# A change to a kernel

A Trainium2 kernel in Tile. Each change is traced through the code before it is run; then its result is given, and at the end why.

## The inputs

From the reference program:

~~~python
D_MODEL = 1024
BATCH = 1
SEQ = 128
DEPTH = 1
DEC_BATCH = 1
DEC_SEQ = 512
PAST_LEN = 128
GRID_W = 64
N_HEADS = 16
N_KV_HEADS = 4
HEAD_DIM = 64
ATT_WIDTH = N_HEADS * HEAD_DIM
KV_WIDTH = N_KV_HEADS * HEAD_DIM
CONV_WIDTH = D_MODEL
CONV_K = 3
D_FF = 2816
Q_BLOCK = 128
ROPE_THETA = 10000.0
AXIS_DIM = HEAD_DIM // 2
N_ADA = 6
EPS = 1e-6
IN_SPLITS = (ATT_WIDTH, KV_WIDTH, KV_WIDTH, CONV_WIDTH, CONV_WIDTH, CONV_WIDTH, D_MODEL, D_MODEL)
IN_WIDTH = 3 * CONV_WIDTH + ATT_WIDTH + 2 * KV_WIDTH + 2 * D_MODEL
kernel_name = "hybrid_diffusion_prefix_gqa_shortconv_step"
_drawn_inputs = setup_inputs
def setup_inputs(seed: int = 0) -> dict:
    key = jax.random.key(seed)
    ks = jax.random.split(key, 24)
    f32 = jnp.float32
    nrm = lambda k, shape, s: (jax.random.normal(k, shape, f32) * s)
    gain = lambda k, shape: 1.0 + 0.05 * jax.random.normal(k, shape, f32)
    return {
        "x_prompt": nrm(ks[0], (BATCH, SEQ, D_MODEL), 1.0),
        "x_sample": nrm(ks[1], (DEC_BATCH, DEC_SEQ, D_MODEL), 1.0),
        "cache_k": nrm(ks[2], (DEC_BATCH, DEPTH, PAST_LEN, N_KV_HEADS, HEAD_DIM), 1.0),
        "cache_v": nrm(ks[3], (DEC_BATCH, DEPTH, PAST_LEN, N_KV_HEADS, HEAD_DIM), 1.0),
        "c": nrm(ks[4], (DEC_BATCH, D_MODEL), 1.0),
        "c_ctx": nrm(ks[5], (D_MODEL,), 1.0),
        "w_ada": nrm(ks[6], (DEPTH, D_MODEL, N_ADA * D_MODEL), 0.5 * D_MODEL ** -0.5),
        "b_ada": nrm(ks[7], (DEPTH, N_ADA * D_MODEL), 0.01),
        "g_pre1": gain(ks[8], (DEPTH, D_MODEL)),
        "g_post1": gain(ks[9], (DEPTH, D_MODEL)),
        "g_pre2": gain(ks[10], (DEPTH, D_MODEL)),
        "g_post2": gain(ks[11], (DEPTH, D_MODEL)),
        "w_in": nrm(ks[12], (DEPTH, D_MODEL, IN_WIDTH), D_MODEL ** -0.5),
        "q_norm": gain(ks[13], (DEPTH, HEAD_DIM)),
        "k_norm": gain(ks[14], (DEPTH, HEAD_DIM)),
        "w_att_out": nrm(ks[15], (DEPTH, ATT_WIDTH, D_MODEL), ATT_WIDTH ** -0.5),
        "conv_w": nrm(ks[16], (DEPTH, CONV_K, CONV_WIDTH), CONV_K ** -0.5),
        "w_conv_out": nrm(ks[17], (DEPTH, CONV_WIDTH, D_MODEL), CONV_WIDTH ** -0.5),
        "w_o": nrm(ks[18], (DEPTH, D_MODEL, D_MODEL), D_MODEL ** -0.5),
        "w_up": nrm(ks[19], (DEPTH, D_MODEL, 2 * D_FF), D_MODEL ** -0.5),
        "conv_ffn": nrm(ks[20], (DEPTH, CONV_K, 2 * D_FF), CONV_K ** -0.5),
        "w_down": nrm(ks[21], (DEPTH, D_FF, D_MODEL), D_FF ** -0.5),
    }
def setup_inputs(seed=0):
    import zlib
    import numpy as np
    out = dict(_drawn_inputs(seed))
    spreads = {}
    factors = {'cache_k': 8.0,
     'cache_v': 8.0,
     'b_ada': 3.529,
     'g_post1': 3.463,
     'g_pre2': 2.903,
     'g_post2': 3.943,
     'q_norm': 8.0}
    for name, (base, spread) in spreads.items():
        noise = np.random.default_rng([zlib.crc32(name.encode()), seed]).standard_normal(out[name].shape)
        drawn = base * np.exp(spread * noise) if base else spread * noise
        out[name] = __import__('jax').numpy.asarray(drawn.astype(out[name].dtype))
    for name, factor in factors.items():
        out[name] = (out[name] * factor).astype(out[name].dtype)
    return out
~~~

## The kernel

This version passes the check below. Parts that the changes do not touch are left out, as marked.

~~~python
import math
from contextlib import ExitStack
import numpy as np
import concourse.bass as bass
import concourse.tile as tile
from concourse import mybir
from concourse.masks import make_identity
from concourse._compat import with_exitstack
F32 = mybir.dt.float32
F32R = mybir.dt.float32r
AF = mybir.ActivationFunctionType
ALU = mybir.AluOpType
AX = mybir.AxisListType
D = 1024
KT = 8
NCTX = 128
NTOK = 640
NT = 5
HD = 64
NH = 16
NKV = 4
# ... lines 22 to 24 left out
HALF = NCOL // 2
NACT = NCOL - 2
NRING = 4
# ... lines 28 to 31 left out
OFF = 192
BLKS = ((0, 320), (320, 640))
ZB = 4
# ... lines 35 to 53 left out
def trunk_layer(ctx, tc, x_prompt, x_sample, cache_k, cache_v, c, c_ctx, w_ada, b_ada, g_pre1, g_post1, g_pre2,
# ... lines 55 to 57 left out
    V, S, G, PE = nc.vector, nc.scalar, nc.gpsimd, nc.tensor
# ... lines 59 to 68 left out
    wp = ctx.enter_context(tc.tile_pool(name="wp", bufs=3))
    ra = ctx.enter_context(tc.tile_pool(name="ra", bufs=1))
    dp = ctx.enter_context(tc.tile_pool(name="dp", bufs=1, space=bass.MemoryType.DRAM))
    early = ExitStack()
    ps = early.enter_context(tc.tile_pool(name="ps", bufs=3, space=bass.MemoryType.PSUM))
    single = ExitStack()
    psa = single.enter_context(tc.tile_pool(name="psa", bufs=1, side="right", space=bass.MemoryType.PSUM))
# ... lines 76 to 81 left out
    def ps2():
        return ps.tile([128, 1024], F32, tag="s2", name=nm("s2"), bufs=3)
    S1 = [psa.tile([128, 512], F32, name=f"s1{x}") for x in "ab"]
    s1_next = [0]
    def ps1():
        s1_next[0] ^= 1
        return S1[1 - s1_next[0]]
# ... lines 89 to 92 left out
    state = {"next": 0, "raw": [], "cut": [], "limit": 10}
    def raw_tile():
        return wp.tile([128, 1024], F32, tag="raw", name=nm("raw"), bufs=3)
    class Unit:
        def __init__(self, parts, n):
            self.parts, self.n = parts, n
        def at(self, k, c0=0, cols=None):
            a = k * self.n + c0
            return tuple(x[:, a:a + (self.n if cols is None else cols)] for x in self.parts)
    def split(raw, eng):
        n = raw.shape[1]
        hi = wp.tile([128, 1024], F32R, tag="whi", name=nm("whi"), bufs=3)
        lo = wp.tile([128, 1024], F32R, tag="wlo", name=nm("wlo"), bufs=3)
        S.activation(hi[:, :n], raw, AF.Copy)
        eng.tensor_tensor(out=lo[:, :n], in0=raw, in1=hi[:, :n].bitcast(F32), op=ALU.subtract)
        return hi, lo
    def fetch(i):
        while len(state["raw"]) < min(i, len(units), state["limit"]):
            w, k0, nk, c0, n = units[len(state["raw"])]
# ... lines 112 to 115 left out
    def cut_upto(m, eng=V):
        while len(state["cut"]) < min(m, len(units), state["limit"]):
            w, k0, nk, c0, n = units[len(state["cut"])]
            raw = state["raw"][len(state["cut"])]
            state["cut"].append(Unit(split(raw[:, :nk * n], eng), n))
    def next_unit(eng=V):
# ... lines 122 to 126 left out
    def mm3(out, ah, al, bh, bl, start, stop):
        PE.matmul(out, ah, bh, start=start, stop=False)
        PE.matmul(out, ah, bl, start=False, stop=False)
        PE.matmul(out, al, bh, start=False, stop=stop)
    def gemm_block(out, unit, xh, xl, blk):
        b0, b1 = BLKS[blk]
# ... lines 133 to 137 left out
        for blk in range(2):
# ... lines 139 to 157 left out
    UH = region(ra, "r0", [KT, NTOK], F32R, "UH")
    UL = region(ra, "r1", [KT, NTOK], F32R, "UL")
# ... lines 160 to 162 left out
        G.tensor_scalar(out=var, in0=ssq, scalar1=inv, scalar2=EPS, op0=ALU.mult, op1=ALU.add)
        G.tensor_tensor(out=r, in0=var, in1=mhalf[:, :n], op=ALU.pow)
# ... lines 165 to 167 left out
    def ada_mm(out, raw, row=0, start=True, stop=True):
# ... lines 169 to 187 left out
    def ada2_fold(acc):
# ... lines 189 to 191 left out
        for which in range(4):
            src = p[:, 16 * which:16 * which + 16].rearrange("p (f r) -> p r f", r=2)
# ... lines 194 to 206 left out
    gp = gates.enter_context(tc.tile_pool(name="gp", bufs=1, side="right"))
    gate0 = gp.tile([128, NTOK], F32, name="gate0")
    atts = ExitStack()
    kvp_ = atts.enter_context(tc.tile_pool(name="kv", bufs=1))
    fixed = ctx.enter_context(ExitStack())
    fixed.enter_context(tc.manual_schedule(engines={mybir.EngineType.PE, mybir.EngineType.Activation, mybir.EngineType.DVE}))
    with tc.tile_pool(name="pro", bufs=2) as pro, tc.manual_schedule(engines={mybir.EngineType.SP}):
# ... lines 214 to 216 left out
        for _ in range(WARM):
            PE.transpose(wps[:, 0:128], ident, ident)
        def load_rows(srcs, eng):
            rows = pro.tile([72, 128], F32, tag="rows", name=nm("rows"), bufs=2)
# ... lines 221 to 257 left out
        xns, rs, xps, pas, es = {}, {}, {}, {}, {}
# ... lines 259 to 270 left out
        def x_copy(t, hf):
            src = xps[t].rearrange("p (k c) -> p k c", c=128)[:, 4 * hf:4 * hf + 4]
            dst = xT[:, 4 * hf:4 * hf + 4, t * 128:(t + 1) * 128]
# ... lines 274 to 277 left out
        def ada1_mm(g, i):
# ... lines 279 to 282 left out
            for k in range(KT):
                j, raw, m = 32 * (k % 4), araws[g][i * n + k * n // KT], k % (KT // n) * 128 * n
                PE.matmul(out[j:j + 32, :], s32[:, 32 * k + 30:32 * k + 62], raw[:, m:m + 128 * n], start=k < 4, stop=k >= 4,
                          tile_position=(0, j))
# ... lines 287 to 310 left out
        KH = kvp_.tile([128, NKV, NTOK], F32R, name="KH")
        KL = kvp_.tile([128, NKV, NTOK], F32R, name="KL")
# ... lines 313 to 317 left out
        def k_done(t, p):
            p = p.rearrange("p (h c) -> p h c", c=128)
            c0 = 0 if t in (0, 5) else t * 128
# ... lines 321 to 355 left out
        kv01, kv23, kv4a = ps2(), ps2(), ps2()
# ... lines 357 to 365 left out
        for f in range(KT):
            g = {0: 2, 2: 3, 4: 4, 5: 5}.get(f - 1)
# ... lines 368 to 373 left out
            if f == 2:
                nc.sync.dma_start(vd[0:NCTX, :], cache_v.rearrange("t h d -> t (h d)"))
                rows2 = load_rows((g_post1, g_pre2, g_post2, conv_w), nc.sync)
                ck = ckrt[:, 0:512].rearrange("p (h i d) -> p h i d", h=NKV, i=2)
# ... lines 378 to 381 left out
                both = [kvp_.tile([128, 9, HD], F32, name=x) for x in ("tabq", "tabk")]
                gains = [x[:, 8:9, :] for x in both]
                tabs = [x[:, 0:8, :].rearrange("p (t s) d -> p t s d", s=2) for x in both]
                for gain, src in zip(gains, (q_norm, k_norm)):
                    nc.sync.dma_start(gain[:, 0, :], src.broadcast_to((128, HD)))
                ada_loads(4, [XT[:, i, :] for i in (0, 1)])
            fetch(min(f + 5, 10))
            if f == 0:
                ada_loads(3, [XT[:, 4, :]] + [araw_tile() for _ in range(3)])
            kv_mm(f, (0, 1))
            if f + 1 < KT:
                g = {0: 1, 1: 2, 3: 3, 5: 4, 6: 5}.get(f)
# ... lines 394 to 399 left out
            if f == KT - 3:
                V.tensor_scalar(out=gains[0], in0=gains[0], scalar1=HD ** -0.5, scalar2=None, op0=ALU.mult)
                for i in range(2):
                    for a in range(2):
                        V.tensor_tensor(out=tabs[i][:, :, 0, a * 32:a * 32 + 32], in0=rt[:, :, 0, a * 32:a * 32 + 32],
                                        in1=gains[i][:, :, a * 32:a * 32 + 32].broadcast_to((128, 4, 32)), op=ALU.mult)
                        for hf in range(2):
                            d0, s0 = a * 32 + hf * 16, a * 32 + (1 - hf) * 16
                            V.tensor_tensor(out=tabs[i][:, :, 1, d0:d0 + 16], in0=rt[:, :, 1, d0:d0 + 16],
                                            in1=gains[i][:, :, s0:s0 + 16].broadcast_to((128, 4, 16)), op=ALU.mult)
            if f == KT - 2:
                cut_upto(9)
                p = ps1()
                k_turn(5, ck, p)
                k_done(5, p)
                ptr = ps1()
                PE.transpose(ptr[:, 0:48], rows2, ident[0:48, 0:48])
                V.tensor_copy(feat[:, 72:120], ptr[:, 0:48])
                V.tensor_scalar(out=feat[:, F_POST1:F_POST2 + KT], in0=feat[:, F_POST1:F_POST2 + KT], scalar1=D ** 0.5, scalar2=None,
                                op0=ALU.mult)
        state["next"] = KT
    AH = region(ra, "r2", [KT, NTOK], F32R, "AH")
    AL = region(ra, "r3", [KT, NTOK], F32R, "AL")
    with tc.tile_pool(name="att", bufs=2) as at:
        PT = at.tile([128, 6, 2, NTOK], F32, name="PT", bufs=1)
        CT = at.tile([128, 4, 128], F32, name="CT", bufs=1)
        flat = PT.rearrange("p s h c -> p s (h c)")
        VS = flat[:, 5].rearrange("p (t c) -> p t c", t=NT)
        def quads(x):
            return x.rearrange("p k c -> p (k c)").bitcast(F32).rearrange("p (c d) -> p c d", d=HD)
        VR = [quads(x) for x in (AL[:, 4:6], AL[:, 6:8], KH[:, 0:2], KL[:, 0:2])]
        VC = AH[:, 6:8].rearrange("p k c -> p (k c)")[:, 0:1024].bitcast(F32).rearrange("p (c d) -> p c d", d=256)
        def v_load(dst, src):
            for i in range(4):
                nc.sync.dma_start(dst[32 * i:32 * i + 32], src.rearrange("(c a) d -> a c d", a=32))
        def v_group(g):
            v_load(VR[g], vd[0:NTOK, g * HD:(g + 1) * HD])
        def rotate(pz, t, i, out, tm, eng=G):
            z = pz.rearrange("p (h d) -> p h d", d=HD)
            if t == 0:
                V.tensor_tensor(out=out, in0=z, in1=gains[i].broadcast_to((128, 4, HD)), op=ALU.mult)
                return
            z5, t5 = z.rearrange("p h (a s e) -> p h a s e", a=2, s=2), tm.rearrange("p h (a s e) -> p h a s e", a=2, s=2)
            sn = tabs[i][:, t - 1, 1, :].rearrange("p (a s e) -> p a s e", a=2, s=2)
            for hf in range(2):
                V.tensor_tensor(out=t5[:, :, :, hf, :], in0=z5[:, :, :, 1 - hf, :],
                                in1=sn[:, :, hf, :].unsqueeze(1).broadcast_to((128, 4, 2, 16)), op=ALU.mult)
            V.tensor_tensor(out=out, in0=z, in1=tabs[i][:, t - 1:t, 0, :].broadcast_to((128, 4, HD)), op=ALU.mult)
            eng.tensor_tensor(out=out, in0=out, in1=tm, op=ALU.add)
        def squares(pz):
            sq = at.tile([128, 4, HD], F32, tag="z", name=nm("sq"), bufs=ZB)
            S.activation(sq, pz.rearrange("p (h d) -> p h d", d=HD), AF.Square)
            return sq
        def factors(sq, rstd):
            ssq = at.tile([128, 4], F32, tag="ssq", name=nm("ssq"), bufs=NT)
            V.reduce_sum(ssq, sq, axis=AX.X)
            G.tensor_scalar(out=ssq, in0=ssq, scalar1=1.0 / HD, scalar2=EPS, op0=ALU.mult, op1=ALU.add)
            G.tensor_tensor(out=rstd, in0=ssq, in1=mhalf[:, :4], op=ALU.pow)
        QH, QL, rq, qfs = {}, {}, {}, {}
        def q_begin(g):
            rq[g] = at.tile([128, NT, 4], F32, tag="rq", name=nm("rq"), bufs=2)
        def q_room(g, t):
            x = at.tile([128, 2, 2, 128], F32R, tag="Q", name=nm("Q"), bufs=4)
            QH[g, t], QL[g, t] = x[:, 0], x[:, 1]
            return QH[g, t], QL[g, t]
        def q_part(pz, g, t, ks):
            sl = slice(t * 128, (t + 1) * 128)
            for k in ks:
                mm3(pz, UH[:, k, sl], UL[:, k, sl], *state["cut"][KT + 2 * g + k // 4].at(k % 4), k == 0, k == KT - 1)
        def q_rotate(pz, g, t, eng=G):
# ... lines 470 to 475 stand in the diff
                PE.transpose(p[:, i * 128:(i + 1) * 128], qfs[g, t][:, 2 * i:2 * i + 2].rearrange("p h d -> p (h d)"), ident)
            src = p[:, 0:256].rearrange("p (i c) -> p i c", i=2)
            qh, ql = q_room(g, t)
            S.activation(qh, src, AF.Copy)
            def low():
                V.tensor_tensor(out=ql, in0=src, in1=qh.bitcast(F32), op=ALU.subtract)
            return low
        def q_turn_both(g):
            p = ps2()
            return [q_turn(g, t, p[:, 512 * t:512 * t + 512]) for t in range(2)]
        def scores(outs, g, t, pi, kh, kl, ks):
            for n, (kk, q) in enumerate(((kh, QH[g, t]), (kl, QH[g, t]), (kh, QL[g, t]))):
                for h in range(2):
                    rows = slice(64 * h, 64 * h + 64)
                    PE.matmul(outs[h], q[rows, pi, :], kk[rows, g, ks], start=n == 0, stop=n == 2, tile_position=(64 * h, 0))
        q_begin(0)
        next_unit()
        next_unit()
        acc = both[1].rearrange("p a d -> p (a d)")[:, 0:256]
# ... lines 495 to 501 stand in the diff
        def ring_load(upto):
            while at_ring[0] < min(upto, len(ring)):
                kind, i = ring[at_ring[0]]
                if kind == "a":
                    ada2_load(i)
                else:
                    state["limit"] = i + 1
                    fetch(i + 1)
                at_ring[0] += 1
        def ring_used(n):
            at_ring[1] += n
            ring_load(at_ring[1] + 3)
        def ada_use(i, p=None):
            p = ada2_mm(i, p)
            ring_used(2)
            return lambda: ada2_keep(i, p, acc)
        ring_load(3)
        warm = at.tile([128, 1], F32, name="warm", bufs=1)
        S.activation(warm, mhalf[:, 0:1], AF.Exp)
        kds, kfs, rks, sqs, pzs = {}, {}, {}, {}, {}
        def k_rotate(t):
            kf, tm = (flat[:, t, 256 * i:256 * i + 256].rearrange("p (h d) -> p h d", d=HD) for i in range(2))
            kds[t] = flat[:, t, 512:1024].rearrange("p (b s d) -> p b s d", s=2, d=HD)
            kfs[t] = kf
            rks[t] = at.tile([128, 4], F32, tag="rk", name=nm("rk"), bufs=NT)
            rotate(kvp[t][:, 0:256], t, 1, kf, tm, V if t in (1, 3) else G)
        def k_copies(t):
            sqs[t] = squares(kvp[t][:, 0:256])
            S.activation(VS[:, t, :], kvp[t][:, 256:512], AF.Copy)
            r = NTOK if t == 0 else t * 128
            nc.sync.dma_start(vd[r:r + 128, :], VS[:, t, :])
            if t == 0:
                nc.sync.dma_start(new_v.rearrange("t h d -> t (h d)"), VS[:, 0, :])
        def k_factors(t):
            factors(sqs.pop(t), rks[t])
        def k_double(t):
            if t == 1:
                for i in range(2):
                    G.tensor_tensor(out=kds[t][:, :, i, :], in0=kfs[t], in1=rks[t].unsqueeze(2).broadcast_to((128, NKV, HD)), op=ALU.mult)
                return
            for h in range(NKV):
                S.activation(kds[t][:, h], kfs[t][:, h:h + 1, :].broadcast_to((128, 2, HD)), AF.Copy, scale=rks[t][:, h:h + 1])
            if t == 0:
                nc.sync.dma_start(new_k, kds[t][:, :, 0, :])
        def k_into(t):
            p = ps2()[:, 0:512]
            k_turn(t, kds[t], p)
            k_done(t, p)
        def q_first(t):
            pzs[t] = ps1()[:, 0:256]
            q_part(pzs[t], 0, t, range(KT))
        def q_rotate_first(t):
            q_rotate(pzs[t], 0, t, V)
            sqs["q", t] = squares(pzs[t])
        def q_factors(t):
            factors(sqs.pop(("q", t)), rq[0][:, t, :])
        def small(tag, n=1, bufs=4):
            return at.tile([128, n], F32, tag=tag, name=nm(tag), bufs=bufs)
        def cut_hi(i):
# ... lines 561 to 567 stand in the diff
            def __init__(self, g, n=None):
                self.g, self.n, self.ctx = g, n, n is None
                if self.ctx:
                    p = ps2().rearrange("p (h i c) -> p h i c", h=2, c=128)
                    for i in range(2):
                        scores([p[:, h, i, :] for h in range(2)], g, 0, i, KCH, KCL, slice(0, 128))
                    self.sc = p[:, :, 0:2, :].rearrange("p h i c -> p i h c")
                    self.pr, self.sm = self.room([128, 4, 128]), small("smc", 4, 1)
                else:
                    qh, self.pi = n // 4, n % 2
                    self.t = 1 + 2 * qh + (qh ^ (n // 2 % 2))
                    self.slot = n if qh == 0 else (4, 5, 2, 3)[n - 4]
                    both = [ps2(), ps2()]
# ... lines 581 to 610 stand in the diff
        class Values:
# ... lines 612 to 652 stand in the diff
        k_rotate(2)
        k_factors(0)
        k_copies(2)
        k_rotate(4)
        k_factors(2)
        k_copies(4)
        q_rotate_first(0)
        k_rotate(1)
        k_factors(4)
        k_double(0)
        k_copies(1)
        q_first(1)
        k_rotate(3)
        k_factors(1)
        k_copies(3)
        v_load(VC, vd[NTOK:NTOK + NCTX, :])
        v_group(0)
        keep = ada_use(0, ps2())
        p = ps2()[:, 0:512]
        k_turn(0, kds[0], p)
        q_first(2)
# ... lines 674 to 679 stand in the diff
        sqs["q", 1] = squares(pzs[1])
# ... lines 681 to 686 stand in the diff
        q_rotate(pzs[2], 0, 2, V)
        k_into(4)
# ... lines 689 to 696 stand in the diff
        low()
        q_part(pz, 0, 3, range(4, KT))
        last.exps(0)
# ... lines 700 to 809 stand in the diff
        if i >= 2 and len(pools) == 1:
            early.close()
            pools.append(ctx.enter_context(tc.tile_pool(name="pb", bufs=1, space=bass.MemoryType.PSUM)))
        return pools[i >= 2].tile([128, 512], F32, tag=f"b{i}", name=nm(f"b{i}"))
    cut, raws, pair, TT = {}, {}, {}, {}
    def hi_of(key, raw, to=None):
        n = raw.shape[1]
        if to is None:
            to = tuple(wp.tile([128, 1024], F32R, tag=x, name=nm(x), bufs=3)[:, :n] for x in ("whi", "wlo"))
        cut[key] = (raw, *to)
        S.activation(to[0], raw, AF.Copy)
    def lo_of(key):
        raw, hi, lo = cut[key]
        V.tensor_tensor(out=lo, in0=raw, in1=hi.bitcast(F32), op=ALU.subtract)
    def block(out, key, half, right, start, stop):
        _, hi, lo = cut[key]
        wh, wl = (y[:, half * 512:half * 512 + 512] for y in (hi, lo))
        th, tl = TT[right]
        for k in range(4):
            ws = slice(k * 128, (k + 1) * 128)
            for n, (p, q) in enumerate(((wh, th), (wh, tl), (wl, th))):
                PE.matmul(out, p[:, ws], q[:, k, :], start=start and k == 0 and n == 0, stop=stop and k == 3 and n == 2,
                          skip_group_check=True)
    def temp(tag):
        return sm_.tile([128, HALF], F32, tag=tag, name=nm(tag), bufs=1)
    def copied(j, tag, b, n=HALF):
        t = pair[j, tag] = temp(tag)[:, 0:n]
        S.activation(t, pair[j][b], AF.Copy)
    def added(dst, j, tag, b):
        V.tensor_tensor(out=dst, in0=pair[j][b], in1=pair.pop((j, tag)), op=ALU.add)
    def minus(out, a, b):
        V.tensor_tensor(out=out, in0=a, in1=b, op=ALU.subtract)
    def minus_both(out, a, b):
        V.scalar_tensor_tensor(out=out, in0=a, scalar=-1.0, in1=b, op0=ALU.mult, op1=ALU.subtract)
    RIGHT = {"A11": "B11", "A12": "B21", "S2": "T2", "S1": "T1", "S3": "T3", "S4": "B22", "A22": "T4"}
    PLACE = {"A11": (0, 0), "A12": (0, 1), "S1": (1, 0), "S2": (1, 1), "S3": (2, 0), "S4": (2, 1), "A22": (3, 0)}
    HT = NTOK // 2
    WA = rb.tile([128, 4 * NTOK], F32, tag="r7a", name="WA")
    WB = rb.tile([128, 3328], F32, tag="r7b", name="WB")
    MS = WB[:, 2 * NTOK:2 * NTOK + 2048]
    ROWS = [WA[:, i * NTOK:(i + 1) * NTOK] for i in range(4)] + [WB[:, i * NTOK:(i + 1) * NTOK] for i in range(4)]
    for i in range(2):
        for h in range(2):
            TT[f"mB{i + 1}{h + 1}"] = tuple(x[:, 4 * i:4 * i + 4, h * HT:(h + 1) * HT] for x in (UH, UL))
    for name, tag in (("T1", "r5a"), ("T2", "r5b"), ("T3", "r6a"), ("T4", "r6b")):
# ... lines 855 to 859 left out
    def whole(out, name):
        hi, lo = TT["m" + name]
        V.tensor_tensor(out=out, in0=hi.bitcast(F32), in1=lo.bitcast(F32), op=ALU.add)
    def right_of(name, x):
        hi, lo = TT["m" + name]
        S.activation(hi, x, AF.Copy)
        V.tensor_tensor(out=lo, in0=x, in1=hi.bitcast(F32), op=ALU.subtract)
# ... lines 867 to 870 left out
    def plain_gemm(n, hi, lo, xh, xl):
        outs = []
        for h, (b0, b1) in enumerate(BLKS):
            outs.append(bank((2 * n + h) % 8)[:, 0:HT])
            for k in range(KT):
                ws = slice(k * 128, (k + 1) * 128)
                mm3(outs[h], hi[:, ws], lo[:, ws], xh[:, k, b0:b1], xl[:, k, b0:b1], k == 0, k == KT - 1)
# ... lines 878 to 886 left out
    def col_load(key, w, c0):
        raw = raws[key] = raw_tile()
        nc.sync.dma_start(raw.rearrange("p (k c) -> p k c", c=128), w[:, c0:c0 + 128].rearrange("(k p) c -> p k c", p=128))
    def mload(n):
# ... lines 891 to 893 left out
        elif n < 2 * NP + KT:
            col_load(("v", n - 2 * NP), w_conv_out, (n - 2 * NP) * 128)
    def msums(m):
        a1, a2 = raws["m", m, 0], raws["m", m, 1]
        s1, s2, s3, s4 = (MS[:, i * 512:(i + 1) * 512] for i in range(4))
        def add(out, a, b):
            V.tensor_tensor(out=out, in0=a, in1=b, op=ALU.add)
        def both():
            add(s1, a2[:, 0:512], a2[:, 512:1024])
            add(s3, a1[:, 0:512], a2[:, 0:512])
        return both, lambda: add(s2, s1, a1[:, 0:512]), lambda: add(s4, s2, a1[:, 512:1024])
    def mhi(m, part):
        src = {0: raws["m", m, 0], 1: MS[:, 0:1024], 2: MS[:, 1024:2048], 3: raws["m", m, 1][:, 512:1024]}[part]
        hi_of(("m", m, part), src)
# ... lines 908 to 910 left out
    def mix(m, extra):
# ... lines 912 to 914 left out
        def step(x):
            b = 1 if x == "A12" else 2 if x in ("S1", "S4") else 0
            part, half = PLACE[x]
            block(pair["m", m][b], ("m", m, part), half, "m" + RIGHT[x], x in ("A11", "A12", "S1"), True)
        def more(i):
            for f in extra.get(i, ()):
# ... lines 921 to 924 left out
        more(0)
# ... lines 926 to 939 left out
        adds = msums(nxt) if nxt else None
# ... lines 941 to 970 left out
    for j in range(KT):
# ... lines 972 to 978 left out
        elif j == 7:
            adds = msums(0)
# ... lines 981 to 988 left out
        for out, (b0, b1) in zip(outs, BLKS):
# ... lines 990 to 1005 left out
        S.activation(x, x, AF.Sigmoid, scale=sign)
# ... lines 1007 to 1010 left out
    for m, (x, i) in enumerate(PAIRS):
# ... lines 1012 to 1014 left out
        before = PAIRS[m - 1] if m else (None, None)
        e, o = 2 * before[1] if m else 0, 2 * before[1] + 1 if m else 0
        if before[0] in ("GA", "GC"):
# ... lines 1018 to 1023 left out
        elif before[0] == "X":
            c0, c1, y0, y1 = ROWS[:4]
# ... lines 1026 to 1032 left out
        elif before[0] == "B":
            c0, c1, y0, y1, b0, b1 = ROWS[:6]
# ... lines 1035 to 1048 left out
    for j in range(KT):
# ... lines 1050 to 1057 left out
        _, hi, lo = cut["v", j]
        outs = plain_gemm(j + 2, hi, lo, BH, BL)
        sg = ROWS[j]
        for out, (b0, b1) in zip(outs, BLKS):
            times(sg[:, b0:b1], out, sg[:, b0:b1])
        V.tensor_tensor(out=sg, in0=sg, in1=MA[:, j, :], op=ALU.add)
# ... lines 1064 to 1069 left out
    UFS = [x[:, 0:4 * NCOL].rearrange("p (k c) -> p k c", c=NCOL) for x in r7]
# ... lines 1071 to 1085 left out
    def right_hi(name, src, a=0, b=HALF):
        S.activation(TT[name][0][:, :, a:b], QUAD[src][:, :, a:b], AF.Copy)
    def right_lo(name, src, a=0, b=HALF):
        V.tensor_tensor(out=TT[name][1][:, :, a:b], in0=QUAD[src][:, :, a:b], in1=TT[name][0][:, :, a:b].bitcast(F32), op=ALU.subtract)
# ... lines 1090 to 1105 left out
        V.tensor_scalar(out=neg, in0=neg, scalar1=-1.0, scalar2=None, op0=ALU.mult)
# ... lines 1107 to 1110 left out
        G.tensor_scalar(out=ssq[t][:, 0:1], in0=ssq[t][:, 0:1], scalar1=D * EPS, scalar2=None, op0=ALU.add)
    def scaled(t, i):
        cs = slice(i * 512, (i + 1) * 512)
        V.tensor_tensor(out=TX[:, 2 + t % 2, cs], in0=(PA, PB)[i][t], in1=WR[:, 1 if t == 0 else 0, cs], op=ALU.mult)
# ... lines 1115 to 1120 left out
        G.tensor_tensor(out=r, in0=r, in1=mhalf[:, 0:1], op=ALU.pow)
# ... lines 1122 to 1126 left out
        V.scalar_tensor_tensor(out=h, in0=TX[:, 2 + t % 2, :], scalar=roots[t], in1=h, op0=ALU.mult, op1=ALU.add)
# ... lines 1128 to 1132 left out
        V.tensor_scalar(out=TX[:, t % 2, :], in0=WR[:, 2 + t % 3, :], scalar1=roots[t], scalar2=None, op0=ALU.mult)
        if t + 3 < NT:
            row_load(t + 3)
    turned = {}
# ... lines 1137 to 1140 left out
    def modulated(t, hf):
        row = 1 if t == 0 else 0
        c0 = 1 if t == 0 else 2 + t * 128
        for k in range(4):
            f = 4 * hf + k
            dst, src = UFS[hf][:, k, c0:c0 + 128], turned[t, hf][:, k * 128:(k + 1) * 128]
            sc, sh = mod[:, 1, row, f:f + 1], mod[:, 2, row, f:f + 1]
# ... lines 1148 to 1156 left out
    room = {}
# ... lines 1158 to 1178 left out
    def plain_copy(j, tok, i):
        dst = crows(j)[i][:, tok * HALF:(tok + 1) * HALF]
        S.activation(dst, plain_out[j, tok, i], AF.Copy, scale=(1.0, -1.0)[i])
    def sums(j):
        if "s" not in room:
            room["s"] = rb.tile([128, 4, 512], F32, tag="r5b", name="SUM")
        s, r = room["s"], raws[j].rearrange("p i c -> p (i c)")
        a21, a11, a12 = r[:, 0:512], r[:, 1024:1536], r[:, 1536:2048]
        return (lambda: V.tensor_tensor(out=s[:, 0:3:2, :], in0=a21.unsqueeze(1).broadcast_to((128, 2, 512)),
                                        in1=r[:, 512:1536].rearrange("p (i c) -> p i c", i=2), op=ALU.add),
                lambda: V.tensor_tensor(out=s[:, 1, :], in0=s[:, 0, :], in1=a11, op=ALU.add),
                lambda: V.tensor_tensor(out=s[:, 3, :], in0=s[:, 1, :], in1=a12, op=ALU.add))
    def left(j, part):
        r = raws[j].rearrange("p i c -> p (i c)")
        if part in (0, 3):
            return r[:, 1024:2048] if part == 0 else r[:, 512:1024]
        return room["s"][:, 2 * part - 2:2 * part, :].rearrange("p i c -> p (i c)")
    def product(j, x):
        b = 1 if x in ("A12", "S1", "S4") else 0
        part, half = PLACE[x]
        block(pair[j][b], (j, part), half, RIGHT[x], x in ("A11", "A12", "S1"), True)
    def acts(j):
        if "y" not in room:
            room["y"] = region(rb, "r7a", [4, NCOL], F32, "Y")
            room["act"] = [rb.tile([128, NRING, NACT], F32R, tag=f"r6{x}", name=f"ACT{x}") for x in "ab"]
# ... lines 1204 to 1218 left out
        V.tensor_tensor(out=ys[0], in0=ys[0], in1=ys[1], op=ALU.mult)
# ... lines 1220 to 1224 left out
    def act_lo(j, eng=V):
        ys, parts = acts(j)
        eng.tensor_tensor(out=parts[1], in0=ys[0], in1=parts[0].bitcast(F32), op=ALU.subtract)
# ... lines 1228 to 1230 left out
            raw = dn["raw"][q] = raw_tile()
            nc.sync.dma_start(raw.rearrange("p (k c) -> p k c", c=512),
                              w_down[q * 256:(q + 1) * 256, 0:512].rearrange("(k p) c -> p k c", p=128))
    def down_hi(q):
        if "wd" not in room:
            room["wd"] = rb.tile([128, 2, 1024], F32R, tag="r7b", name="WD")
        S.activation(room["wd"][:, 0, :], dn["raw"][q], AF.Copy)
    def down_lo(q, eng=V):
        hi, lo = (room["wd"][:, i, :] for i in range(2))
        eng.tensor_tensor(out=lo, in0=dn["raw"][q], in1=hi.bitcast(F32), op=ALU.subtract)
    def wd_step(pm, t, act, w, start, stop):
        c0 = 0 if t == 0 else 1 + t * 128
        mm3(pm, act[0][:, c0:c0 + 128], act[1][:, c0:c0 + 128], *w, start, stop)
    def down(k, late=False):
# ... lines 1245 to 1251 left out
        for n, (i, h) in enumerate(((0, 0), (0, 1), (1, 0))):
            for t in range(NT):
                c0 = 0 if t == 0 else 1 + t * 128
                PE.matmul(dn["pms"][t], acts(k)[1][i][:, c0:c0 + 128], w[h], start=False, stop=n == 2 and k == NJ - 1)
    def strassen(j):
# ... lines 1257 to 1288 left out
        if nxt:
            adds = sums(nxt)
# ... lines 1291 to 1333 left out
    half = {}
    def half_load(q):
        raw = raws["o", q] = raw_tile()
# ... lines 1337 to 1340 left out
        half[q] = Unit(cut["o", q][1:], 512)
# ... lines 1342 to 1453 left out
    adds = right_sums(0, HALF)
# ... lines 1455 to 1470 left out
    adds = sums(2)
# ... lines 1472 to 1522 left out
        V.tensor_tensor(out=EX[:, t, cs], in0=pm, in1=G2[:, row, cs], op=ALU.mult)
# ... lines 1524 to 1528 left out
        G.tensor_tensor(out=second, in0=second, in1=first, op=ALU.add)
        G.tensor_tensor(out=second, in0=second, in1=mhalf[:, 0:1], op=ALU.pow)
# ... lines 1531 to 1603 left out
def kernel(**inputs):
# ... lines 1605 to 1614 left out
    for name, a in arrays.items():
        args.append(nc.dram_tensor(name, a.shape, _mybir.dt.from_np(a.dtype), kind="ExternalInput").ap())
    for i, (shape, dtype) in enumerate(_OUTS):
        dt = _mybir.dt.from_np(_np.dtype(dtype))
        args.append(nc.dram_tensor(f"out_{i}_dram", shape, dt, kind="ExternalOutput").ap())
# ... lines 1620 to 1623 left out
~~~

## The check

Each version is built for the chip and then run in the instruction-level simulator with its race detector on. The run must end, and the outputs must be finite and agree with the reference within bounds. A version can fail by a data race, a semaphore race, a deadlock, NaN or inf, wrong values, a read of memory that it has not written, or a refusal by the build. The simulator fills memory that was never written with NaN and refuses most reads of bytes that still belong to an earlier tile. Tile gives a tile its slot at its first write; tiles of one tag take their slots in the order in which the code first writes them, while other ready work may be reordered; a deadlock over slots is found when the kernel is built.

## Change 1, to the kernel above

~~~diff
--- before.py
+++ after.py
@@ -470,6 +470,8 @@
             tm = at.tile([128, 4, HD], F32, tag="z", name=nm("zt"), bufs=ZB)
             qf = qfs[g, t] = at.tile([128, 4, HD], F32, tag="qf", name=nm("qf"), bufs=2)
             rotate(pz, t, 0, qf, tm, eng)
+        def q_scale(g, t, eng=G):
+            eng.tensor_tensor(out=qfs[g, t], in0=qfs[g, t], in1=rq[g][:, t, :].unsqueeze(2).broadcast_to((128, 4, HD)), op=ALU.mult)
         def q_turn(g, t, p=None):
             p = ps1() if p is None else p
             for i in range(2):
@@ -495,7 +497,7 @@
         def ada_raws(a, b):
             return [("a", i) for i in range(2 * a, 2 * b)]
         ring = ada_raws(0, 1)
-        order = ["u10", 1, "u11", 2, "u12", 3, 4, "u13", 5, 6, "u14", 7, 8, "u15", 9, 10, "u16", 11, 12, 13, 14, "u17", 15, "u18"]
+        order = ["u10", 1, "u11", 2, "u12", 3, 4, "u13", 5, 6, "u14", 7, 8, "u15", 9, 10, "u16", 11, 12, "u17", 13, 14, "u18", 15]
         for x in order:
             ring += ada_raws(x, x + 1) if isinstance(x, int) else [("u", int(x[1:]))]
         at_ring = [0, 0]
@@ -561,7 +563,7 @@
             raw = state["raw"][i]
             hi, lo = (wp.tile([128, 1024], F32R, tag=x, name=nm(x), bufs=3) for x in ("whi", "wlo"))
             S.activation(hi, raw, AF.Copy)
-            V.tensor_tensor(out=lo, in0=raw, in1=hi.bitcast(F32), op=ALU.subtract)
+            G.tensor_tensor(out=lo, in0=raw, in1=hi.bitcast(F32), op=ALU.subtract)
             state["cut"].append(Unit((hi, lo), units[i][4]))
             ring_used(1)
         class Step:
@@ -581,30 +583,26 @@
                     for b0, b1 in BLKS:
                         scores([x[:, OFF + b0:OFF + b1] for x in both], g, self.t, self.pi, KH, KL, slice(b0, b1))
                     self.sc = [x[:, OFF:OFF + NTOK] for x in both]
-                    self.pr, self.sm = self.room([128, 2, NTOK]), small("sm", 2)
+                    self.pr, self.sm = self.room([128, 2, NTOK]), small("sm", 2, 3)
             def room(self, shape):
                 return at.tile(shape, F32, tag="pr", name=nm("pr"), bufs=2)
             def exps(self, h):
                 if self.ctx:
                     mx = small("mxc", 4, 1)
                     V.tensor_reduce(out=mx.rearrange("p (i h) -> p i h", h=2), in_=self.sc, axis=AX.X, op=ALU.max, negate=True)
-                    V.tensor_tensor(out=mx, in0=mx, in1=rq[self.g][:, 0, :], op=ALU.mult)
                     for i in range(4):
-                        S.activation(self.pr[:, i, :], self.sc[:, i // 2, i % 2, :], AF.Exp, bias=mx[:, i:i + 1],
-                                     scale=rq[self.g][:, 0, i:i + 1], accum_out=self.sm[:, i:i + 1])
+                        S.activation(self.pr[:, i, :], self.sc[:, i // 2, i % 2, :], AF.Exp, bias=mx[:, i:i + 1], accum_out=self.sm[:, i:i + 1])
                     return
-                mx, low = small("mx"), small("mr")
+                mx = small("mx", 1, 2)
                 V.tensor_reduce(out=mx, in_=self.sc[h], axis=AX.X, op=ALU.max, negate=True)
-                rs = rq[self.g][:, self.t, 2 * self.pi + h:2 * self.pi + h + 1]
-                S.activation(low, mx, AF.Copy, scale=rs)
-                S.activation(self.pr[:, h, :], self.sc[h], AF.Exp, bias=low, scale=rs, accum_out=self.sm[:, h:h + 1])
+                S.activation(self.pr[:, h, :], self.sc[h], AF.Exp, bias=mx, accum_out=self.sm[:, h:h + 1])
             def shares(self):
                 V.reciprocal(self.sm, self.sm)
                 if self.ctx:
                     G.tensor_tensor(out=self.pr, in0=self.pr, in1=self.sm.unsqueeze(2).broadcast_to((128, 4, 128)), op=ALU.mult)
                     return
-                for h in range(2):
-                    G.tensor_tensor(out=self.pr[:, h, :], in0=self.pr[:, h, :], in1=self.sm[:, h:h + 1].broadcast_to((128, NTOK)), op=ALU.mult)
+                G.tensor_tensor(out=self.pr[:, 0, :], in0=self.pr[:, 0, :], in1=self.sm[:, 0:1].broadcast_to((128, NTOK)), op=ALU.mult)
+                S.activation(self.pr[:, 1, :], self.pr[:, 1, :], AF.Copy, scale=self.sm[:, 1:2])
             def turned(self):
                 dst = CT.rearrange("p h c -> p (h c)") if self.ctx else flat[:, self.slot]
                 V.transpose(dst, self.pr.rearrange("p h c -> p (h c)"))
@@ -612,41 +610,66 @@
             def __init__(self, g, half):
                 self.g, self.half = g, half
                 self.p = ps2()
-            def out(self, i, h, a, b):
+            def out(self, i, side, a, b):
                 o = 512 * (i % 2) if i < 2 else 0
-                return (self.p if i < 2 else S1[i - 2])[64 * h:64 * h + 64, o + a:o + b]
+                return (self.p if i < 2 else S1[i - 2])[64 * side:64 * side + 64, o + a:o + b]
             def own(self):
-                ct = CT.rearrange("p (i h) (j b) -> p h j i b", h=2, b=32)
+                ct = CT.rearrange("p m (j b) -> p j m b", b=32)
                 for j in range(4):
                     for i in range(4):
                         rows = slice(32 * i, 32 * i + 32)
-                        for h in range(2):
-                            PE.matmul(self.out(i, h, 0, 64), VC[rows, j, self.g * HD:(self.g + 1) * HD], ct[rows, h, j], start=j == 0,
-                                      stop=j == 3, tile_position=(32 * i, 64 * h))
-            def part(self, blocks):
+                        PE.matmul(self.out(i, j % 2, 0, 128), VC[rows, j, self.g * HD:(self.g + 1) * HD], ct[rows, j], start=j < 2,
+                                  stop=j >= 2, tile_position=(32 * i, 64 * (j % 2)))
+            def part(self, pairs):
                 s0 = 2 * self.half
-                for c in blocks:
+                for n in pairs:
                     for i in range(4):
                         rows = slice(32 * i, 32 * i + 32)
-                        for h in range(2):
-                            PE.matmul(self.out(i, h, 64, 192), VR[self.g][rows, c, :], PT[rows, s0:s0 + 4, h, 32 * c:32 * c + 32],
-                                      start=c == 0, stop=c == 19, tile_position=(32 * i, 64 * h))
-            def views(self):
-                a, q, c0 = (64, 2, 384) if self.half else (0, 3, 0)
-                dst = [x[:, 2 * self.g:2 * self.g + 2, c0:c0 + 128 * q].rearrange("p k (q i b) -> p i q k b", q=q, i=4) for x in (AH, AL)]
-                for i in range(2):
-                    yield S1[i][:, a:192].rearrange("p (q k b) -> p q k b", k=2, b=32), [x[:, 2 + i] for x in dst]
-                src = self.p.rearrange("p (e c) -> p e c", e=2)[:, :, a:192].rearrange("p e (q k b) -> p q k e b", k=2, b=32)
-                yield src, [x[:, 0:2].rearrange("p e q k b -> p q k e b") for x in dst]
+                        for c in (2 * n, 2 * n + 1):
+                            PE.matmul(self.out(i, c % 2, 128, 384), VR[self.g][rows, c, :], PT[rows, s0:s0 + 4, :, 32 * c:32 * c + 32],
+                                      start=n == 0, stop=n == 9, tile_position=(32 * i, 64 * (c % 2)))
+            def ends(self):
+                q, c0 = (2, 384) if self.half else (3, 0)
+                return q, [x[:, 2 * self.g:2 * self.g + 2, c0:c0 + 128 * q] for x in (AH, AL)]
+            def rooms(self):
+                a, q = (128, 2) if self.half else (0, 3)
+                w, s0 = 384 - a, 4 if self.half else 0
+                room = PT[:, s0:s0 + 2].rearrange("p s h c -> p (s h c)")
+                odd = room[0:64, 0:4 * w].rearrange("p (i c) -> p i c", i=4)
+                self.all = room[:, 4 * w:6 * w].rearrange("p (k c) -> p k c", k=2)
+                dst = self.all.rearrange("p k (q i b) -> p i q k b", q=q, i=4)
+                both = self.p.rearrange("p (e c) -> p e c", e=2)[:, :, a:384]
+                return a, odd, dst, both
+            def copies(self, i):
+                a, odd, dst, both = self.rooms()
+                if i < 2:
+                    S.activation(odd[:, 2 + i], S1[i][64:128, a:384], AF.Copy)
+                else:
+                    S.activation(odd[:, 0:2], both[64:128], AF.Copy)
+            def adds(self, i):
+                a, odd, dst, both = self.rooms()
+                for h in range(2):
+                    rows = slice(64 * h, 64 * h + 64)
+                    if i < 2:
+                        x, y = (z.rearrange("p (q k h b) -> p h q k b", h=2, k=2, b=32)[:, h] for z in (S1[i][0:64, a:384], odd[:, 2 + i]))
+                        V.tensor_tensor(out=dst[rows, 2 + i], in0=x, in1=y, op=ALU.add)
+                    else:
+                        x, y = (z.rearrange("p e (q k h b) -> p h q k e b", h=2, k=2, b=32)[:, h] for z in (both[0:64], odd[:, 0:2]))
+                        V.tensor_tensor(out=dst[rows, 0:2].rearrange("p e q k b -> p q k e b"), in0=x, in1=y, op=ALU.add)
+            def sums(self):
+                for i in (1, 0, 2):
+                    self.copies(i)
+                for i in (1, 0, 2):
+                    self.adds(i)
             def high(self):
-                for src, (hi, lo) in self.views():
-                    S.activation(hi, src, AF.Copy)
-            def low(self):
-                for src, (hi, lo) in self.views():
-                    V.tensor_tensor(out=lo, in0=src, in1=hi.bitcast(F32), op=ALU.subtract)
-        def gate_part(p, c0, c1, ks):
+                _, (hi, lo) = self.ends()
+                S.activation(hi, self.all, AF.Copy)
+            def low(self, eng=G):
+                _, (hi, lo) = self.ends()
+                eng.tensor_tensor(out=lo, in0=self.all, in1=hi.bitcast(F32), op=ALU.subtract)
+        def gate_part(p, c0, c1, ks, u=16):
             for k in ks:
-                mm3(p, *state["cut"][16].at(k), UH[:, k, c0:c1], UL[:, k, c0:c1], k == 0, k == KT - 1)
+                mm3(p, *state["cut"][u].at(k), UH[:, k, c0:c1], UL[:, k, c0:c1], k == 0, k == KT - 1)
         q_first(0)
         k_rotate(0)
         k_copies(0)
@@ -674,6 +697,7 @@
         k_factors(3)
         q_factors(0)
         keep()
+        q_scale(0, 0)
         q_rotate(pzs[1], 0, 1, V)
         k_double(2)
         k_done(0, p)
@@ -681,6 +705,7 @@
         k_double(4)
         k_double(1)
         q_factors(1)
+        q_scale(0, 1)
         k_into(2)
         for low in q_turn_both(0):
             low()
@@ -689,8 +714,11 @@
         k_double(3)
         sqs["q", 2] = squares(pzs[2])
         pz = ps1()[:, 0:256]
+        other = s1_next[0]
         q_part(pz, 0, 3, range(4))
         last = Step(0)
+        q_factors(2)
+        q_scale(0, 2, V)
         k_into(1)
         k_into(3)
         low = q_turn(0, 2)
@@ -700,110 +728,137 @@
         last.shares()
         v_group(1)
         def third(pz=pz):
-            q_factors(2)
             q_rotate(pz, 0, 3)
             sq = squares(pz)
-            third_after.append(lambda: factors(sq, rq[0][:, 3, :]))
+            third_after.append(lambda: (factors(sq, rq[0][:, 3, :]), q_scale(0, 3)))
         third_after = []
         after = []
-        n_ada, v = 1, None
+        n_ada = 1
         q_begin(1)
-        CUTS = {(0, 1): 10, (0, 2): 11, (0, 6): 12, (1, 1): 13, (1, 6): 14, (2, 1): 15, (2, 6): 16, (3, 6): 17}
-        BLK = {3: 0, 4: 1, 8: 2}
+        CUTS = {(0, 1): 10, (0, 2): 11, (0, 5): 12, (1, 0): 13, (1, 5): 14, (2, 0): 15, (2, 5): 16, (3, 0): 17, (3, 5): 18}
+        TURNS = {0: 2, 2: 4, 4: 3, 5: 5, 7: 6}
+        TF = {2: 3, 4: 4, 5: 5, 7: 6}
+        QS = {2: 3, 3: 5, 4: 6, 7: 7, 8: 9}
+        QF = {1: 4, 3: 5, 4: 6, 7: 7, 8: 9}
+        BLK = {3: 0, 4: 1}
+        ORDER = {0: "A T x0 l F t K s c".split(), 1: "V x0 x1 t s".split(),
+                 2: "c1 c0 c2 A a1 a0 T x0 a2 x1 l Q t H s L K R v".split(), 3: "x0 x1 F t Q s R".split(),
+                 4: "T x0 x1 l F t Q s R".split(), 5: "A T x0 x1 l F t K s c".split(), 6: "V x0 x1 t s".split(),
+                 7: "c1 c0 c2 A a1 a0 T x0 a2 x1 l Q t H s L K R".split(), 8: "x0 x1 F t Q s R".split()}
+        FIRST = {1: "x0 x1 third t Q s R c 3 F".split(), 2: "A T x0 x1 l t K s c".split()}
+        LAST = {3: "x0 x1 F t G s g".split(), 4: "T x0 x1 l F t G s g".split(), 5: "A x0 x1 F t K s c".split(),
+                7: "c1 c0 c2 A a1 a0 x0 a2 x1 t H s L K".split(), 8: "x0 x1 F t s".split()}
+        v, qt, pz, held, low = None, None, None, None, None
         for g in range(NKV):
-            if g and g + 1 < NKV:
+            more = g + 1 < NKV
+            if g and more:
                 q_begin(g + 1)
             for i in range(0 if g else 1, 9):
                 st = Step(g, i - 1 if i else None)
-                more = g + 1 < NKV
-                turn = {0: (g, 2), 3: (g, 3), 4: (g, 4), 5: (g + 1, 0), 8: (g + 1, 1)}.get(i)
-                qt = {0: (g, 4), 3: (g + 1, 0), 4: (g + 1, 1), 5: (g + 1, 2), 8: (g + 1, 3)}.get(i)
-                if (g, i) == (0, 2):
-                    qt = (0, 4)
-                turn, qt = (x if x and x[0] < NKV else None for x in (turn, qt))
-                blk = BLK.get(i) if not more else None
-                low = q_turn(*turn) if turn else None
-                if i == 1 and g:
-                    v = Values(g - 1, 1)
-                    v.part(range(10))
-                elif i == 2 and g:
-                    v.part(range(10, 20))
-                elif i == 6:
-                    v = Values(g, 0)
-                    v.own()
-                    v.part(range(9))
-                elif i == 7:
-                    v.part(range(9, 20))
-                for h in range(1 if st.ctx else 2):
-                    st.exps(h)
-                if low:
-                    low()
-                if (g, i) == (0, 1):
-                    third()
-                last.turned()
-                if qt:
-                    pz = ps1()[:, 0:256]
-                    q_part(pz, *qt, range(KT))
-                if blk is not None:
-                    c0, c1 = 256 * blk, min(256 * blk + 256, NTOK)
-                    pz = ps1()[:, 0:c1 - c0]
-                    gate_part(pz, c0, c1, range(KT))
-                for f in after:
-                    f()
-                after = []
-                keep = None
-                if i in (2, 4, 7) or (i == 0 and g):
-                    keep = ada_use(n_ada, S1[0][:, 256:384] if i == 7 or (i == 2 and g) else None)
-                    n_ada += 1
-                out = v if i == 7 or (i == 2 and g) else None
-                if out:
-                    out.high()
-                st.shares()
-                if out:
-                    out.low()
-                if keep:
-                    keep()
-                if (g, i) in CUTS:
-                    cut_hi(CUTS[g, i])
-                if qt:
-                    q_rotate(pz, *qt)
-                    sq = squares(pz)
-                    after.append(lambda sq=sq, qt=qt: factors(sq, rq[qt[0]][:, qt[1], :]))
-                if (g, i) == (0, 1):
-                    after += third_after
-                if blk is not None:
-                    S.activation(gate0[:, c0:c1], pz, AF.Copy)
-                if (g, i) == (2, 1):
-                    v_group(2)
-                    v_group(3)
-                last = st
+                for x in (FIRST.get(i) if g == 0 and i in FIRST else LAST.get(i) if not more and i in LAST else ORDER[i]):
+                    if x == "T":
+                        turn = (TF if g == 0 else TURNS)[i]
+                        low = q_turn(g + turn // NT, turn % NT, S1[1]) if g + turn // NT < NKV else None
+                    elif x == "l":
+                        if low:
+                            low()
+                    elif x == "A":
+                        keep = ada_use(n_ada, S1[1][:, 384:512])
+                        n_ada += 1
+                    elif x == "K":
+                        keep()
+                    elif x == "V":
+                        if g or i == 6:
+                            v = Values(g if i == 6 else g - 1, int(i != 6))
+                            if i == 6:
+                                v.own()
+                            v.part(range(10))
+                    elif x in ("c0", "c1", "c2"):
+                        if v:
+                            v.copies(int(x[1]))
+                    elif x in ("a0", "a1", "a2"):
+                        if v:
+                            v.adds(int(x[1]))
+                    elif x == "H":
+                        if v:
+                            v.high()
+                    elif x == "L":
+                        if v:
+                            v.low()
+                        v = None
+                    elif x in ("x0", "x1"):
+                        st.exps(int(x[1]))
+                    elif x == "t":
+                        last.turned()
+                        last = None
+                    elif x == "s":
+                        st.shares()
+                        last = st
+                    elif x == "Q":
+                        q = (QF if g == 0 else QS)[i]
+                        qt = (g + q // NT, q % NT) if g + q // NT < NKV else None
+                        if qt:
+                            pz = S1[0 if (g, i) != (0, 1) else other][:, 0:256]
+                            q_part(pz, *qt, range(KT))
+                    elif x == "R":
+                        if qt:
+                            q_rotate(pz, *qt)
+                            held = (squares(pz), qt)
+                    elif x == "F":
+                        if held:
+                            sq, qt = held
+                            factors(sq, rq[qt[0]][:, qt[1], :])
+                            q_scale(*qt)
+                        held, qt = None, None
+                    elif x == "third":
+                        third()
+                    elif x == "3":
+                        third_after[0]()
+                    elif x == "c":
+                        if (g, i) in CUTS:
+                            cut_hi(CUTS[g, i])
+                    elif x == "G":
+                        blk = BLK[i]
+                        pz = S1[0][:, 0:256]
+                        gate_part(pz, 256 * blk, 256 * blk + 256, range(KT))
+                    elif x == "g":
+                        S.activation(gate0[:, 256 * blk:256 * blk + 256], pz, AF.Copy)
+                    elif x == "v":
+                        if g == 2:
+                            v_group(2)
+                            v_group(3)
+                    else:
+                        raise KeyError(x)
         assert 2 * n_ada == 4 * KT and at_ring[0] == len(ring)
         state["limit"], state["next"] = 1 << 20, 18
-        gate1 = ps2()
+        gate1 = ps2()[:, OFF:OFF + NTOK]
         def gate1_part(blk, ks):
             b0, b1 = BLKS[blk]
             for k in ks:
-                mm3(gate1[:, OFF + b0:OFF + b1], *state["cut"][17].at(k), UH[:, k, b0:b1], UL[:, k, b0:b1], k == 0, k == KT - 1)
+                mm3(gate1[:, b0:b1], *state["cut"][17].at(k), UH[:, k, b0:b1], UL[:, k, b0:b1], k == 0, k == KT - 1)
         fetch(20)
+        pz = S1[0][:, 0:128]
+        gate_part(pz, 512, NTOK, range(KT))
+        S.activation(gate0[:, 512:], pz, AF.Copy)
         gate1_part(0, range(KT))
         ada2_fold(acc)
         last.turned()
         S.activation(warm, mhalf[:, 0:1], AF.Sigmoid)
         cut_upto(19)
-        gate1_part(1, range(2))
+        gate1_part(1, range(3))
         v = Values(NKV - 1, 1)
-        for n in range(3):
-            v.part(range(7 * n, min(7 * n + 7, 20)))
-            gate1_part(1, range(2 * n + 2, 2 * n + 4))
+        v.part(range(10))
+        v.sums()
+        gate1_part(1, range(3, KT))
         v.high()
-        v.low()
+        v.low(V)
     atts.close()
     rb = ctx.enter_context(tc.tile_pool(name="rb", bufs=1))
     MA = region(rb, "r4", [KT, NTOK], F32, "MA")
     S.activation(MA[:, KT - 2, :], gate0, AF.Sigmoid)
     gates.close()
     sm_ = ctx.enter_context(tc.tile_pool(name="sm", bufs=2))
-    S.activation(MA[:, KT - 1, :], gate1[:, OFF:OFF + NTOK], AF.Sigmoid)
+    S.activation(MA[:, KT - 1, :], gate1, AF.Sigmoid)
     single.close()
     pools = [ctx.enter_context(tc.tile_pool(name="pa", bufs=1, side="right", space=bass.MemoryType.PSUM))]
     def bank(i):
~~~

### Trace

**Step 1, hunks in order.**
- `q_scale`: new; multiplies `qfs[g, t]` (tag "qf", 2 slots) by `rq[g][:, t, :]`.
- `order`: ring order of `raw` loads, u17 and u18 moved.
- `cut_hi`: the low half moves from DVE to Pool; tags "whi"/"wlo", 3 slots each.
- `Step`: scores arrive scaled; "sm" gets 3 slots, "mx" 2, "mr" goes; one share moves to ACT.
- `Values`: the two column halves now hold even and odd key blocks; columns 0:384 of two `S1` banks and one `ps2`; sums staged in `PT` slots 0:2 or 4:6.
- `gate_part`: unit argument.
- Prologue: `q_scale` calls, `other`, `q_factors(2)` moved.
- Main loop: table driven (`CUTS`, `TURNS`, `TF`, `QS`, `QF`, `ORDER`, `FIRST`, `LAST`).
- Tail: gate0's last block and gate1 views.

**Step 2, does each query get scaled before its turn?**
(0,0) and (0,1) are scaled before `q_turn_both(0)`, and (0,2) before `q_turn(0, 2)`. In i=1 of g=0, "3" scales (0,3) and "F" scales (0,4); they turn at i=2 (`TF[2]=3`) and i=4 (`TF[4]=4`). Later parts are (1,0) at i=3, (1,1) at i=4, (1,2) at i=7, (1,4) at i=8, and (1,3) at g=1, i=2 through `QS[2]=3`. Each "R" is followed by an "F" before the next "R". Turns are 2 at i=0, 4 at i=2, 3 at i=4, then 5 and 6 at i=5 and i=7. Steps need t=1 at i=1,2, t=2 at i=3,4, t=4 at i=5,6 and t=3 at i=7,8, so every turn precedes its scores. "qf" never holds more than two.

**Step 3, "Q" slots (4).**
For g=1 the allocations are (1,0), (1,1), (1,2), (1,4), then (1,3) at i=4. (1,0) was last read by the context scores of i=0, so the fifth finds a free slot. (2,0) at i=5 takes over from (1,1), last read by scores at i=2.

**Step 4, `Values`.**
Own output covers columns 0:128 with `start=j < 2`, `stop=j >= 2`, so each side's group closes before `part` opens columns 128:384. The four row tiles i go to four banks: two of `self.p`, `S1[0]` and `S1[1]`. The PSUM page of the Trainium skill forbids different row tiles in one bank; that does not occur here.
Column order (q k h b) matches `PT[rows, s0:s0+4, :, ...]`, with `CT` supplying (k h b) for q=0. Staging needs 6·384 = 2304 of 2560 columns. It overwrites slots 0 and 1 after `part(range(10))` has read them; slot 0 is next transposed into at i=2 of the next group. "A" in i=7 writes `S1[1][:, 384:512]` while 0:384 still holds values, but a start clears bits, not data. "T" and "Q" overwrite `S1[1]` and `S1[0]` only after "a1" and "a0". This part is sound.

**Step 5, ring count.**
"A" occurs at i=2,5,7 in g=0 and at i=0,2,5,7 in g=1..3: 3+12 = 15, so `n_ada` ends at 16 and 2·16 = 32 = 4·8. Consumption runs u10, 1, u11, 2, u12, 3, 4, u13, 5, 6, u14, and so on to u18, 15, which equals `order`. The assert holds.

**Step 6, is a "whi" slot free at each `cut_hi`?**
Each unit takes one "whi" and one "wlo" of three, so unit n reuses a slot that must come from a finished unit. `q_part` reads `state["cut"][KT + 2 * g + k // 4]`: g=1 reads u10 and u11, g=2 reads u12 and u13, g=3 reads u14 and u15.
- u10 at (0,1): u7 belongs to the key/value GEMM and is done.
- u11 at (0,2): u8 was last read by (0,4) at (0,1). Free.
- u12 at (0,5): u9 was likewise last read at (0,1). Free.
- u13 at (1,0): the holders are u10, u11 and u12. u12 is first read at (1,3). u10 and u11 have one reader still to come: `q_part` for (1,3), which `QS[2]=3` places in g=1, i=2.

So at (1,0) all three slots belong to tiles with reads still to be written in later program text. In the version before, `(1, 1): 13` stood after the last g=1 part, (1,4) at i=0; this change moves the part later and the cut earlier.

**Step 7, can the wait for u13 be met?**
`fixed.enter_context(tc.manual_schedule(engines={... PE, ... Activation, ... DVE}))` holds these three queues to the written order. No printed line closes `fixed` before the attention loop.
ACT in g=1, i=0 ends with "c": `S.activation(hi, raw, AF.Copy)` is u13's first write to "whi". It needs u10, u11 or u12 released. After it on ACT come the exps of i=1.
PE reaches `q_part(pz, 1, 3, range(KT))` in i=2 only after `Step(1, 1)`, whose scores take `both = [ps2(), ps2()]`.
`ps2` has 3 slots. In i=1 `Step(1, 0)` takes two and `Values(0, 1)` takes one. The scores of i=2 therefore need at least one tile of i=1's step, which is released when the DVE maximum and ACT's `AF.Exp` have read it; or `Values`' tile, whose "c2" copy on ACT is in i=2. Two tiles are needed, and every release sits on ACT behind u13's high half.
The cycle is: ACT `hi` of u13 → release of u10 → PE `q_part` (1,3) → PE scores of `Step(1, 1)` → ACT exps of i=1 → ACT `hi` of u13.

**Step 8, is there an escape?**
Could u11 or u12 free a slot instead? u11 is read by the same (1,3) part (k=4..7), and u12 is first read by (2,0) at g=1, i=3, later still. Could Pool's freedom help? Only `lo` moved to Pool; `hi` stays on ACT. No escape remains. The same conflict repeats at (2,0), where u15 needs u12, read until (2,3) at g=2, i=2.

**Step 9, remaining places.**
The gate blocks cover 0:256, 256:512 and 512:640. u18 is cut at (3,5), after u15's last read at g=3, i=2, so `cut_upto(19)` has nothing left. `copies` and `adds` read PSUM on ACT and DVE only; `low` on Pool reads SBUF.

**Step 10, weighing.**
The arithmetic, turn order, bank use and ring order all check. The one fault is the fourth live "whi"/"wlo" tile at g=1, i=0, with every release behind the same ACT instruction. It follows from fixed queue orders, not from timing. Forecast: a deadlock over slots, expected to be found when the kernel is built.

Verdict before the run: it deadlocks (chance of passing: 5 in 100).

### Result

The version deadlocked.

~~~text
DeadlockException: Deadlock detected!
Tile raw_238_1682 (needed by I-1683, InstDMACopy from kernel.py::167) is waiting for a slot of tag 'raw' of pool 'wp' (bufs=3); all of that tag's slots are held by raw_210_1501, raw_231_1654, raw_232_1656.
Tile whi_236_1678 (needed by I-1680, InstActivation from kernel.py::565) is waiting for a slot of tag 'whi' of pool 'wp' (bufs=3); all of that tag's slots are held by whi_148_1081, whi_162_1149, whi_195_1335.
Tile s2_246_1791 (needed by I-1793, InstMatmult from kernel.py::492) is waiting for a slot of tag 's2' of pool 'ps' (bufs=3); all of that tag's slots are held by s2_239_1684, s2_240_1685, s2_243_1700.
If the tiles on a line above must be live at the same time, raise bufs= for their tag or give some of them another tag.
  line 1675, in kernel: with _tile.TileContext(nc, schedule_with_timeline_sim=True) as tc:
~~~

## Trying a fix

Steps 6 and 7 found it: whi_236 is u13's; whi_148, whi_162 and whi_195 are u10, u11, u12. s2_246 and raw_238 wait behind it. Cuts 13, 15 and also 17 must follow the i=2 part, before the i=3 one, with `order` matching.

~~~diff
--- before.py
+++ after.py
@@ -498,5 +498,5 @@
             return [("a", i) for i in range(2 * a, 2 * b)]
         ring = ada_raws(0, 1)
-        order = ["u10", 1, "u11", 2, "u12", 3, 4, "u13", 5, 6, "u14", 7, 8, "u15", 9, 10, "u16", 11, 12, "u17", 13, 14, "u18", 15]
+        order = ["u10", 1, "u11", 2, "u12", 3, 4, 5, "u13", 6, "u14", 7, 8, 9, "u15", 10, "u16", 11, 12, 13, "u17", 14, "u18", 15]
         for x in order:
             ring += ada_raws(x, x + 1) if isinstance(x, int) else [("u", int(x[1:]))]
@@ -736,5 +736,5 @@
         n_ada = 1
         q_begin(1)
-        CUTS = {(0, 1): 10, (0, 2): 11, (0, 5): 12, (1, 0): 13, (1, 5): 14, (2, 0): 15, (2, 5): 16, (3, 0): 17, (3, 5): 18}
+        CUTS = {(0, 1): 10, (0, 2): 11, (0, 5): 12, (1, 2): 13, (1, 5): 14, (2, 2): 15, (2, 5): 16, (3, 2): 17, (3, 5): 18}
         TURNS = {0: 2, 2: 4, 4: 3, 5: 5, 7: 6}
         TF = {2: 3, 4: 4, 5: 5, 7: 6}
@@ -743,5 +743,5 @@
         BLK = {3: 0, 4: 1}
         ORDER = {0: "A T x0 l F t K s c".split(), 1: "V x0 x1 t s".split(),
-                 2: "c1 c0 c2 A a1 a0 T x0 a2 x1 l Q t H s L K R v".split(), 3: "x0 x1 F t Q s R".split(),
+                 2: "c1 c0 c2 A a1 a0 T x0 a2 x1 l Q t H s L K R c v".split(), 3: "x0 x1 F t Q s R".split(),
                  4: "T x0 x1 l F t Q s R".split(), 5: "A T x0 x1 l F t K s c".split(), 6: "V x0 x1 t s".split(),
                  7: "c1 c0 c2 A a1 a0 T x0 a2 x1 l Q t H s L K R".split(), 8: "x0 x1 F t Q s R".split()}
~~~

At i=2, `c` now follows `Q`, so u13, u15 and u17 take the slots of u10, u12 and u14 after their last reads; u14, u16 and u18 then take those of u11, u13 and u15. u13 and u15 are still cut before i=3 reads them. The ring consumes 5, u13, 6 and so on, as `order` now loads, so three raw slots suffice. The remaining risk is a fault in the new staging or PSUM reuse that the deadlock hid. Chance of passing: 85 in 100.

The patched version passed the check.

The pass confirms that the later cuts with the matching `order` free the slots; the patched version was not run on a chip. The patch cures the fault and gives up only the early cuts at (1, 0), (2, 0) and (3, 0). "must follow the i=2 part" is too strong: for the slots it is enough that the part does not wait, on its own engine or through others, behind the cut's high half, and cut 17 need not precede i=3, since only `gate1_part` reads it. The "c" left in `ORDER[0]` now does nothing.

## Why change 1 failed

A slot is free only after its last reader runs, so for at least one slot of the tag that reader must not wait, on its own engine or through others, behind the new tile's first write. The rule follows from the code, and the message agrees.

On a chip. The build stops while the instructions are being ordered, so no program exists and nothing reaches a chip.

The trace in hindsight. The forecast was right, and by the real cause; steps 6 and 7 decided it. Step 8 names the repeat at (2, 0) but not the one at (3, 0), where unit 17 meets units 14, 15 and 16 while (3, 3) still has to read 14 and 15. The run stopped before it could show either. The patched version moves all three cuts and their ring entries, and leaves `Values` and `q_scale` as the change wrote them. Its pass settles for the simulator the doubts closed in steps 4 and 9; the ring order of step 5 held for its own tables, and the patch changed both together; no run shows whether the later cuts needed the new `order`.

To carry over. When a change moves a tile's first write earlier or its slot-mates' last reads later on manually ordered engines, count the live tiles of that tag at the new write; if they fill the slots, check that some release does not wait, on its own engine or through others, behind that same write.
